# A change to a kernel

A Trainium2 kernel in raw Bass. Each change is traced through the code before it is run; then its result is given, and at the end why.

## The inputs

From the reference program:

~~~python
D_MODEL = 1024
BATCH = 1
SEQ = 256
DEPTH = 2
GRID_W = 64
CTX_LEN = 256
EPS = 1e-6
A_HEADS = 4
A_HEAD_DIM = 128
A_WIDTH = A_HEADS * A_HEAD_DIM
SHORT_CONV_W = 5
DELTA_CHUNK = 64
B_Q_HEADS = 8
B_KV_HEADS = 2
B_HEAD_DIM = 64
B_GROUP = B_Q_HEADS // B_KV_HEADS
B_WIDTH = B_Q_HEADS * B_HEAD_DIM
B_KV_WIDTH = B_KV_HEADS * B_HEAD_DIM
ROPE_AXIS_PAIRS = B_HEAD_DIM // 4
ROPE_THETA = 10000.0
Q_BLOCK = 128
OFF_Z_A = 3 * A_WIDTH
OFF_BA_A = OFF_Z_A + A_WIDTH
OFF_Q_B = OFF_BA_A + 4 * A_HEADS
OFF_K_B = OFF_Q_B + B_WIDTH
OFF_V_B = OFF_K_B + B_KV_WIDTH
HYB_IN_WIDTH = OFF_V_B + B_KV_WIDTH
MIX_WIDTH = A_WIDTH + B_WIDTH
CONF_WIDTH = D_MODEL
CONF_KERNEL = 31
FFN_HIDDEN = ((8 * D_MODEL + 3 * 256 - 1) // (3 * 256)) * 256
N_EVEN = (DEPTH + 1) // 2
N_ODD = DEPTH // 2
F32 = jnp.float32
DEPTH_2 = 4
N_MIXERS = 3
ALPHA = (2.0 * DEPTH_2) ** 0.25
BETA = (8.0 * DEPTH_2) ** -0.25
LN_EPS = 1e-5
HEAD_NORM_EPS = 1e-6
HGRN_EXPAND = 128
HGRN_DK = HGRN_EXPAND
def setup_inputs(seed=0):
    out = dict(first_inputs(seed))
    for name, value in second_inputs(seed + 1).items():
        if name != "x":
            out[name + "_2"] = value
    return out
def setup_inputs(seed=0):
    import zlib
    import numpy as np
    out = dict(_drawn_inputs(seed))
    spreads = {}
    factors = {'g_ffn_post': 2.836,
     'hyb_out_norm': 3.832,
     'hyb_q_norm': 8.0,
     'hyb_k_norm': 8.0,
     'conf_b_in': 8.0,
     'conf_dw_b': 5.493,
     'conf_ln_g': 3.162,
     'conf_ln_b': 8.0,
     'conf_b_out': 5.935,
     'hgrn_norm_w_2': 8.0,
     'hgrn_lb_logits_2': 6.299,
     'mlstm_norm_w_2': 8.0,
     's5_a_re_2': 64.0,
     's5_a_im_2': 63.272,
     's5_log_dt_2': 64.0,
     's5_b_re_2': 64.0,
     's5_b_im_2': 64.0,
     's5_c_re_2': 64.0,
     's5_c_im_2': 64.0}
    for name, (base, spread) in spreads.items():
        noise = np.random.default_rng([zlib.crc32(name.encode()), seed]).standard_normal(out[name].shape)
        drawn = base * np.exp(spread * noise) if base else spread * noise
        out[name] = __import__('jax').numpy.asarray(drawn.astype(out[name].dtype))
    for name, factor in factors.items():
        out[name] = (out[name] * factor).astype(out[name].dtype)
    return out
~~~

## The kernel

This version passes the check below. Parts that the changes do not touch are left out, as marked.

~~~python
from contextlib import ExitStack
import numpy as np
# ... lines 3 to 8 stand in the diff
AXX = mybir.AxisListType.X
P = 128
D = 1024
KC = D // P
T = 256
TT = T // P
FFN = 2816
FC = FFN // P
# ... lines 17 to 23 stand in the diff
B_PAIRS = 4
# ... lines 25 to 63 left out
def columns_of(table):
    at, out = 0, {}
# ... lines 66 to 69 left out
VEC_AT, VEC_N = columns_of(VECTORS)
CONST_AT, CONST_N = columns_of(CONSTANTS)
class Signal:
    def __init__(self, sem):
        self.sem, self.count = sem, 0
    def events(self, n):
        first = self.count + 1
        self.count += n
        return [(self.sem, first + i) for i in range(n)]
    def event(self):
        return self.events(1)[0]
class Chain:
    def __init__(self, eng, sem):
        self.eng, self.sem, self.count = eng, sem, 0
    def link(self, ins):
        self.count += 1
        ins.then_inc(self.sem, 1)
        self.eng.wait_ge(self.sem, self.count)
class Job:
# ... lines 89 to 108 stand in the diff
        self.nc = nc
        def sb(name, shape, dt=F32):
            return ctx.enter_context(nc.sbuf_tensor(name, shape, dt))
# ... lines 112 to 117 stand in the diff
        self.mod = sb("modulation", [P, COND, 2])
# ... lines 119 to 125 stand in the diff
        self.used = sem("slab_used")
        self.consts_loaded = sem("consts_loaded")
        self.act_chain = sem("act_chain")
        self.dve_chain = sem("dve_chain")
        self.pool_chain = sem("pool_chain")
        self.bank_full = [Signal(sem(f"bank{i}_full")) for i in range(BANKS)]
        self.bank_free = [Signal(sem(f"bank{i}_free")) for i in range(BANKS)]
        self.last_free = [None] * BANKS
# ... lines 134 to 140 stand in the diff
    def counter(self, name):
        if name not in self.counters:
            self.counters[name] = Signal(self.sem(name))
        return self.counters[name]
    def job(self, free=None):
        b = self.jobs % BANKS
        self.jobs += 1
        job = Job(self.psum[:, b, :], self.last_free[b], self.bank_full[b].event(),
                  free or self.bank_free[b].event())
        self.last_free[b] = job.free
        return job
    def take(self, n):
        return [self.job() for _ in range(n)]
    def v(self, name, i=0, n=1, rows=P):
        at = VEC_AT[name][0] + i
        return self.vec[0:rows, at:at + n]
    def c(self, name, i=0, n=None, rows=P):
        at, size = CONST_AT[name]
        n = size if n is None else n
        return self.const[0:rows, at + i:at + i + n]
    def area(self, at, *shape):
        n = 1
        for s in shape:
            n *= s
        assert at + n <= self.work_n, (at, shape)
        flat = self.work[:, at:at + n]
        if len(shape) == 1:
            return flat
        if len(shape) == 2:
            return flat.rearrange("p (a b) -> p a b", b=shape[1])
        return flat.rearrange("p (a b c) -> p a b c", b=shape[1], c=shape[2])
def over_chunks(ap, n):
    return ap.unsqueeze(1).broadcast_to([ap.shape[0], n, ap.shape[1]])
# ... lines 174 to 176 left out
class Stage:
    def __init__(self, core):
        self.k = core
        self.setup()
# ... lines 181 to 187 left out
        pass
# ... lines 189 to 199 stand in the diff
        self.silu_ready = self.k.counter("silu_ready").events(2)
# ... lines 201 to 212 left out
class Modulation(Stage):
    def __init__(self, core, layer):
        self.layer = layer
# ... lines 216 to 221 stand in the diff
        k = self.k
        pe.wait_ge(*k.silu_ready)
# ... lines 224 to 230 stand in the diff
                                      start=(c == 0), stop=(c == KC - 1))
        mm.then_inc(self.job.full[0], 1)
    def vector(self, dve):
        k, chain = self.k, self.k.dve
        dve.wait_ge(*self.job.full)
        bias = k.v("b_mod", self.layer * COND, COND).unsqueeze(2).broadcast_to([P, COND, 2])
# ... lines 237 to 239 left out
        def gain(i, part, name, cond, add):
# ... lines 241 to 250 left out
def root_inverse(act, chain, out, sums, eps, free=None):
    ins = act.activation(out, sums, ACT.Ln, bias=eps)
    if free is None:
        chain.link(ins)
    else:
# ... lines 256 to 264 stand in the diff
        self.sq = k.area(AT_SQ, KC, T)
        self.rs = k.area(AT_RS, T)
# ... lines 267 to 272 stand in the diff
        for c in range(KC):
            act.wait_ge(*self.x_ready[c])
            act.activation(self.sq[:, c, :], self.x[:, c, :], ACT.Square).then_inc(self.squared[c][0], 1)
        act.wait_ge(*self.job.full)
        if self.root_free:
# ... lines 278 to 283 stand in the diff
            pe.wait_ge(*self.squared[c])
            mm = pe.matmul(self.job.ap[:, 0:T], self.k.c("mean"), self.sq[:, c, :],
                           start=(c == 0), stop=(c == KC - 1))
        mm.then_inc(self.job.full[0], 1)
# ... lines 288 to 301 stand in the diff
        k = self.k
        self.y = k.area(AT_Y, KC, T)
        self.sq = k.area(AT_SQ, KC, T)
        self.rs = k.area(AT_RS, T)
# ... lines 306 to 316 left out
            self.centred = k.counter("centred").event()
# ... lines 318 to 324 stand in the diff
        k = self.k
        out = job.ap[:, tiles * T:(tiles + 1) * T]
# ... lines 327 to 342 stand in the diff
            begin(pe, job)
# ... lines 344 to 359 left out
    def scalar(self, act):
# ... lines 361 to 366 stand in the diff
                    b = self.bias[:, c:c + 1] if self.bias is not None else 0.0
                    ins = act.activation(self.y[:, c, :], job.ap[:, t * T:(t + 1) * T], ACT.Identity, bias=b)
# ... lines 369 to 374 left out
            root_inverse(act, k.act, self.rs, self.sum_job.ap[:, 0:T], k.eps[:, 0:1], self.sum_job.free)\
                .then_inc(self.root[0], 1)
# ... lines 377 to 396 stand in the diff
                dve.scalar_tensor_tensor(k.h[:, c, :], self.y[:, c, :], self.rms_gain[:, c:c + 1], k.h[:, c, :],
                                         ALU.mult, ALU.add).then_inc(self.h_new[c][0], 1)
            dve.wait_ge(*self.h_new[-1])
# ... lines 400 to 405 stand in the diff
                dve.wait_ge(*self.gate_used[c])
                dve.scalar_tensor_tensor(self.y[:, c, :], k.h[:, c, :], ALPHA, self.y[:, c, :], ALU.mult, ALU.add)\
# ... lines 408 to 413 stand in the diff
# ... lines 414 to 416 left out
        dve.tensor_copy(self.rs, self.sum_job.ap[:, 0:T]).then_inc(self.sum_job.free[0], 1)
# ... lines 418 to 425 stand in the diff
        dve.wait_ge(*self.h_new[-1])
class GateUp(Stage):
    def __init__(self, core, x, x_ready):
        self.x, self.x_ready = x, x_ready
# ... lines 430 to 464 stand in the diff
# ... lines 465 to 489 left out
class HybridProjection(Stage):
    def setup(self):
        k = self.k
        self.a = k.area(H_A, KC, T2)
        self.norms = [PreNorm(k, k.area(H_END, KC, T), [(k.consts_loaded, 64)] * KC, self.a[:, :, 0:T],
                              k.coef[:, 1, :], k.mod[:, 0:KC, 1]),
                      PreNorm(k, k.h[:, :, :], k.h_ready, self.a[:, :, T:T2],
                              k.coef[:, 0, :], k.mod[:, 0:KC, 0])]
        self.gate_jobs = k.take(2)
        self.beta = k.area(H_GATE, T2)[0:8, :]
        self.g = k.area(H_GATE + T2, T2)[0:8, :]
        self.g_abs = k.area(H_GATE + 2 * T2, T2)[0:8, :]
        lat = slice(T, T2)
        q, kk, v = k.area(H_Q, A_HEADS, T), k.area(H_K, A_HEADS, T2), k.area(H_V, A_HEADS, T2)
        z, qb = k.area(H_Z, A_HEADS, T), k.area(H_QB, B_PAIRS, T)
        every = slice(0, T2)
        self.chunks = [(q[:, h, :], lat, "conv") for h in range(4)] + [(kk[:, h, :], every, "conv") for h in range(4)]
# ... lines 507 to 512 stand in the diff
# ... lines 513 to 523 left out
        self.normed = k.counter("head_normed").events(len(self.heads))
        self.turn_jobs = k.take(5)
        self.turned = k.counter("rope_done").events(5)
        self.sq = k.area(AT_SQ, 2, T2)
        self.rs = k.area(AT_SQ + 2 * T2, 2, T2)
        k.hyb = self
    def tensor(self, pe):
        k = self.k
# ... lines 532 to 535 left out
        for job, name in zip(self.gate_jobs, ("hyb_beta_w", "hyb_g_w")):
            begin(pe, job)
            w = k.v(name, 0, KC * 8).rearrange("p (k c) -> p k c", k=KC)
            for c in range(KC):
                mm = pe.matmul(job.ap[0:8, 0:T2], w[:, c, :], self.a[:, c, :], start=(c == 0), stop=(c == KC - 1))
            mm.then_inc(job.full[0], 1)
# ... lines 542 to 548 stand in the diff
# ... lines 549 to 576 left out
        k.act.link(act.activation(self.g_abs, self.g_abs, ACT.Exp, scale=-1.0))
        act.activation(self.g_abs, self.g_abs, ACT.Ln, bias=k.eps[0:8, 2:3]).then_inc(self.gate_exp[0], 1)
# ... lines 579 to 583 left out
        for n, (job, (x, tokens, kind)) in enumerate(zip(self.jobs, self.chunks)):
# ... lines 585 to 597 left out
        for i, (x, _, scale) in enumerate(self.heads):
# ... lines 599 to 677 left out
        self.out_ready = k.counter("attention_out").events(n // 2)
# ... lines 679 to 765 left out
        self.job = k.job(self.turned)
# ... lines 767 to 769 left out
        self.ready = k.counter("delta_columns").event()
# ... lines 771 to 804 left out
    def __init__(self, core, seq):
        self.seq = seq
        super().__init__(core)
# ... lines 808 to 829 left out
        self.x_ready = k.counter("inverse_x").events(4 * len(LEVELS))
# ... lines 831 to 871 left out
        for i, (job, src) in enumerate(zip(self.tok_jobs, (self.kf, self.kf, self.vf, self.vf))):
# ... lines 873 to 972 left out
        for i, job in enumerate(self.tok_jobs):
# ... lines 974 to 1122 left out
    def __init__(self, core, delta):
        self.delta = delta
        super().__init__(core)
# ... lines 1126 to 1130 left out
        self.sq = k.area(H_V, TT, A_HEADS, P)
        self.jobs = k.take(TT)
        self.root = k.counter("readout_root").events(TT)
        self.ready = k.counter("readout_ready").events(TT)
# ... lines 1135 to 1178 left out
class ConformerIn(Stage):
    def __init__(self, core, x, x_ready):
        self.x, self.x_ready = x, x_ready
        super().__init__(core)
    def setup(self):
        k = self.k
# ... lines 1185 to 1190 stand in the diff
        self.conv_ready = k.counter("conf_conv").events(KC)
        self.jobs = [k.job(e) for e in self.ready]
    def tensor(self, pe):
# ... lines 1194 to 1200 stand in the diff
                        pe.wait_ge(*self.x_ready[c])
                    mm = k.weights.matmul(pe, job.ap[:, half * T:(half + 1) * T],
# ... lines 1203 to 1205 left out
    def scalar(self, act):
        k = self.k
        for j, job in enumerate(self.jobs):
# ... lines 1209 to 1211 left out
            act.activation(self.gate[:, j % 2, :], job.ap[:, T:2 * T], ACT.Sigmoid,
                           bias=k.v("conf_b_in", KC + j)).then_inc(self.gated[j][0], 1)
# ... lines 1214 to 1235 left out
class ConformerNorm(Stage):
    def __init__(self, core, x, x_ready):
        self.x, self.x_ready = x, x_ready
        super().__init__(core)
    def setup(self):
        k = self.k
        self.sq, self.rs = k.area(AT_SQ, KC, T), k.area(AT_RS, T)
# ... lines 1243 to 1247 left out
        self.scaled = k.counter("conf_scaled").event()
        self.ready = k.counter("conf_act").events(KC)
        self.root_free, k.root_free = k.root_free, self.scaled
    def tensor(self, pe):
        for job, src, ready in ((self.mean_job, self.x, self.x_ready), (self.var_job, self.sq, self.squared)):
# ... lines 1253 to 1257 left out
    def scalar(self, act):
# ... lines 1259 to 1266 left out
        for c in range(KC):
            act.activation(self.x[:, c, :], self.x[:, c, :], ACT.Silu, bias=k.v("conf_ln_b", c),
                           scale=k.v("conf_ln_g", c)).then_inc(self.ready[c][0], 1)
# ... lines 1270 to 1278 left out
def conformer(k):
    a = k.area(AT_A, KC, T)
    pre = PreNorm(k, k.h[:, :, :], k.h_ready, a, k.coef[:, 0, :], k.mod[:, 0:KC, 0])
    conv = ConformerIn(k, a, pre.ready)
    norm = ConformerNorm(k, conv.conv, conv.conv_ready)
    return [pre, conv, norm, OutProjection(k, conv.conv, norm.ready, KC, rms_gain=k.coef[:, 2, :],
                                           bias=k.v("conf_b_out", 0, KC))]
MIXERS["conformer"] = conformer
M_OUT = AT_A
# ... lines 1288 to 1293 left out
M_ATT = M_E + 2 * KC * T
# ... lines 1295 to 1316 stand in the diff
class HgrnIn(Stage):
    def __init__(self, core, layer):
        self.layer = layer
        super().__init__(core)
# ... lines 1321 to 1326 stand in the diff
        self.q_ready = k.counter("mixer_q").events(4)
# ... lines 1328 to 1330 left out
        self.jobs = [k.job(e) for e in self.q_ready + self.f_taken + self.v_ready + self.g_ready]
# ... lines 1332 to 1341 left out
        self.ready = k.counter("decay_cumulated").event()
# ... lines 1343 to 1351 stand in the diff
            act.wait_ge(*self.bound_shift)
# ... lines 1353 to 1355 left out
        for j in range(4):
            act.wait_ge(*self.jobs[j].full)
            act.activation(self.q[:, 2 * j:2 * j + 2, :], pair(self.jobs[j]), ACT.Silu).then_inc(self.q_ready[j][0], 1)
# ... lines 1359 to 1363 left out
        k.act.link(act.activation(self.kk, self.raw, ACT.Sigmoid, scale=-1.0))
        k.act.link(act.activation(self.soft, self.raw, ACT.Abs))
        k.act.link(act.activation(self.soft, self.soft, ACT.Exp, scale=-1.0))
        act.activation(self.soft, self.soft, ACT.Ln, bias=k.eps[:, 2:3]).then_inc(self.log1p[0], 1)
# ... lines 1368 to 1431 left out
class HgrnAttention(Stage):
    def __init__(self, core, src):
        self.src = src
        super().__init__(core)
# ... lines 1436 to 1439 left out
        self.att = k.area(M_ATT, HEADS, 3, P)
# ... lines 1441 to 1444 left out
        self.jobs = []
# ... lines 1446 to 1449 left out
        self.out_ready = k.counter("mixer_out_copied").events(4)
        self.sq_ready = k.counter("mixer_out_squared").events(4)
        self.out_jobs = [k.job(e) for e in self.sq_ready]
        self.sum_jobs = k.take(4)
        self.root = k.counter("mixer_root").events(4)
        self.ready = k.counter("mixer_ready").events(4)
# ... lines 1456 to 1482 left out
        for j, job in enumerate(self.out_jobs):
# ... lines 1484 to 1491 left out
        for j, job in enumerate(self.sum_jobs):
# ... lines 1493 to 1502 left out
        sq = self.e[:, 0, :].rearrange("p (c t) -> p c t", t=T)
        for j, job in enumerate(self.out_jobs):
# ... lines 1505 to 1507 left out
        for j, job in enumerate(self.sum_jobs):
# ... lines 1509 to 1549 left out
        rs = self.e[:, 0, :].rearrange("p (c t) -> p c t", t=T)
        gain = k.v("hgrn_norm_w", 1 if self.src.layer else 0)
# ... lines 1552 to 1558 left out
    def take(self, dve, l):
        k = self.k
        at = 0 if l == 0 else 2 + 4 * (l - 1)
        if l == 0:
            dve.wait_ge(*self.cleared)
        for j, job in enumerate(self.jobs[l]):
# ... lines 1565 to 1576 left out
            ins.then_inc(self.taken[at + j][0], 1)
            if l == len(H_LEVELS) - 1:
                dve.wait_ge(*self.taken[at + j])
def hgrn(layer):
    def make(k):
# ... lines 1582 to 1588 stand in the diff
# ... lines 1589 to 1592 left out
L_SQ = M_K
L_ROWS = M_B
class MlstmIn(Stage):
# ... lines 1596 to 1601 stand in the diff
# ... lines 1602 to 1606 left out
        self.jobs = [k.job(e) for e in self.qk_taken + self.v_ready + self.o_ready]
# ... lines 1608 to 1614 left out
    def tensor(self, pe):
        k = self.k
        for job, name in zip(self.gate_jobs, ("mlstm_i_w", "mlstm_f_w")):
            begin(pe, job)
            w = k.v(name, 0, KC * 8).rearrange("p (k c) -> p k c", k=KC)
            for c in range(KC):
# ... lines 1621 to 1629 stand in the diff
# ... lines 1630 to 1689 left out
class MlstmAttention(Stage):
    def __init__(self, core, src):
        self.src = src
        super().__init__(core)
# ... lines 1694 to 1696 left out
        self.att = k.area(M_ATT, HEADS, 3, P)
        self.dt = k.area(L_DT, 2, 3 * P)
        self.den, self.en = k.area(L_DEN, 2, T), k.area(L_EN, 2, T)
        self.sq = k.area(L_SQ, KC, T)
# ... lines 1701 to 1706 left out
        self.h_ready = k.counter("mlstm_h").events(n)
# ... lines 1708 to 1717 left out
        self.ready = k.counter("mixer_ready").events(4)
    def tensor(self, pe):
        k, src = self.k, self.src
# ... lines 1721 to 1748 left out
        sq = k.area(L_SQ, KC * T)
        for j, job in enumerate(self.sum_jobs):
# ... lines 1751 to 1771 left out
        sq = k.area(L_SQ, KC * T)
        for j, job in enumerate(self.sum_jobs):
# ... lines 1774 to 1776 left out
        for j, job in enumerate(self.sum_jobs):
# ... lines 1778 to 1782 left out
    def vector(self, dve):
        k, chain = self.k, self.k.dve
        for h in range(HEADS + 1):
# ... lines 1786 to 1797 left out
            if h < HEADS:
                dve.wait_ge(*self.exp[h])
                dve.wait_ge(*self.score_jobs[h].full)
                att = self.att[:, h, :, :].rearrange("p a b -> p (a b)")
# ... lines 1802 to 1815 left out
    def divide(self, dve, h):
# ... lines 1817 to 1822 left out
        dve.tensor_tensor(self.out[:, h, :], self.nd_jobs[h].ap[:, 0:T], den, ALU.mult)\
           .then_inc(self.h_ready[h][0], 1)
def mlstm(k):
# ... lines 1826 to 1832 stand in the diff
# ... lines 1833 to 1839 left out
class S5In(Stage):
# ... lines 1841 to 1846 stand in the diff
        self.loaded = k.counter("s5_matrices_loaded")
# ... lines 1848 to 1850 left out
# ... lines 1851 to 1857 stand in the diff
            act.wait_ge(*e)
        act.dma_start(k.area(S_BC, 4096), k.s5_bc).then_inc(self.loaded.sem, 16)
# ... lines 1860 to 1872 left out
        mult, add, sub = ALU.mult, ALU.add, ALU.subtract
# ... lines 1874 to 1915 left out
    for part in (PI_1, PI_2, PI_3):
# ... lines 1917 to 1920 left out
    def __init__(self, core, src):
        self.src = src
        super().__init__(core)
# ... lines 1924 to 1935 left out
        self.h_ready = k.counter("s5_state").events(n)
        self.y_ready = k.counter("s5_y").events(KC)
        self.ready = k.counter("mixer_ready_act").events(KC)
# ... lines 1939 to 2034 left out
# ... lines 2035 to 2041 stand in the diff
    a = k.area(AT_A, KC, T)
    for name in which:
# ... lines 2044 to 2053 stand in the diff
def program(nc, stream, vec, const, x, ctx_x, s5_bc, out, which):
    n_slabs = stream.shape[0]
    with ExitStack() as ctx:
        k = Core(nc, ctx, vec, const)
        k.eps = ctx.enter_context(nc.sbuf_tensor("epsilons", [P, 4], F32))
# ... lines 2059 to 2062 left out
        eps_ready = k.sem("eps_ready")
        block = ctx.enter_context(nc.Block())
        @block.sync
        def _(sp):
            sp.dma_start(k.const[:, :], const).then_inc(k.consts_loaded, 16)
            sp.dma_start(k.vec[:, :], vec).then_inc(k.consts_loaded, 16)
            sp.dma_start(k.h[:, :, :], x).then_inc(k.consts_loaded, 16)
# ... lines 2070 to 2076 stand in the diff
            sp.dma_start(out, k.h[:, :, :]).then_inc(stored, 16)
            sp.wait_ge(stored, 16)
# ... lines 2079 to 2169 left out
    for part, (wb, wc) in enumerate(((i["s5_b_re_2"][0], i["s5_c_re_2"][0]), (i["s5_b_im_2"][0], i["s5_c_im_2"][0]))):
# ... lines 2171 to 2228 left out
~~~

## The check

Each version is built for the chip and then run in the instruction-level simulator with its race detector on. The run must end, and the outputs must be finite and agree with the reference within bounds. A version can fail by a data race, a semaphore race, a deadlock, NaN or inf, wrong values, a read of memory that it has not written, or a refusal by the build. The simulator fills memory that was never written with NaN and refuses most reads of bytes that still belong to an earlier tile.

## Change 1, to the kernel above

~~~diff
--- before.py
+++ after.py
@@ -3,6 +3,7 @@
 import concourse.bass as bass
 from concourse import mybir
 F32 = mybir.dt.float32
+F32R = mybir.dt.float32r
 U32 = mybir.dt.uint32
 ALU = mybir.AluOpType
 ACT = mybir.ActivationFunctionType
@@ -17,7 +18,8 @@
 COND = 6 * D // P
 SLAB = 2048
 SLAB_TILES = SLAB // P
-RING = 9
+RING = 5
+SPLITS = 2
 BANK = 512
 BANKS = 8
 A_HEADS = 4
@@ -89,20 +91,66 @@
     def __init__(self, ap, before, full, free):
         self.ap, self.before, self.full, self.free = ap, before, full, free
 class Weights:
-    def __init__(self, ring, loaded, used):
-        self.ring, self.loaded, self.used = ring, loaded, used
+    def __init__(self, ring, parts, loaded, used, rounded, split):
+        self.ring, self.parts, self.loaded, self.used = ring, parts, loaded, used
+        self.rounded, self.split_done = rounded, split
         self.at, self.release = 0, False
+        self.split_slabs = []
+        self.count = 0
+        self.rounded_to = self.split_to = 0
+    def reserve(self, n, split):
+        first = self.count
+        if split:
+            self.split_slabs += range(first, first + n)
+        self.count += n
+        return first
     def next(self, pe):
-        pe.wait_ge(self.loaded[self.at % RING], 16 * (self.at // RING + 1))
-        self.release = self.at > 0
-        slab = self.ring[:, self.at % RING, :]
+        i = self.at
+        self.release = i > 0
         self.at += 1
-        return slab
+        if i in self.split_slabs:
+            s = self.split_slabs.index(i)
+            pe.wait_ge(self.split_done, s + 1)
+            return self.parts[:, s % SPLITS, 0, :], self.parts[:, s % SPLITS, 1, :]
+        pe.wait_ge(self.loaded[i % RING], 16 * (i // RING + 1))
+        return self.ring[:, i % RING, :],
+    def free(self, i):
+        if i in self.split_slabs:
+            return self.split_done, self.split_slabs.index(i) + 1
+        return self.used, i + 1
+    def round_through(self, act, last):
+        while self.rounded_to < len(self.split_slabs) and self.split_slabs[self.rounded_to] <= last:
+            s = self.rounded_to
+            i = self.split_slabs[s]
+            act.wait_ge(self.loaded[i % RING], 16 * (i // RING + 1))
+            if s >= SPLITS:
+                act.wait_ge(self.used, self.split_slabs[s - SPLITS] + 1)
+            for half in range(2):
+                cols = slice(half * SLAB // 2, (half + 1) * SLAB // 2)
+                act.activation(self.parts[:, s % SPLITS, 0, cols], self.ring[:, i % RING, cols], ACT.Identity)\
+                   .then_inc(self.rounded, 1)
+            self.rounded_to += 1
+    def split_through(self, dve, last):
+        while self.split_to < len(self.split_slabs) and self.split_slabs[self.split_to] <= last:
+            s = self.split_to
+            i = self.split_slabs[s]
+            for half in range(2):
+                cols = slice(half * SLAB // 2, (half + 1) * SLAB // 2)
+                dve.wait_ge(self.rounded, 2 * s + half + 1)
+                ins = dve.tensor_tensor(self.parts[:, s % SPLITS, 1, cols], self.ring[:, i % RING, cols],
+                                        self.parts[:, s % SPLITS, 0, cols].bitcast(F32), ALU.subtract)
+            ins.then_inc(self.split_done, 1)
+            self.split_to += 1
     def matmul(self, pe, *args, **kw):
         mm = pe.matmul(*args, **kw)
         if self.release:
             mm.then_inc(self.used, 1)
             self.release = False
+        return mm
+    def product(self, pe, out, w, x, start, stop):
+        terms = [(w[0], x[0])] if len(w) == 1 else [(w[0], x[0]), (w[0], x[1]), (w[1], x[0])]
+        for i, (a, b) in enumerate(terms):
+            mm = self.matmul(pe, out, a, b, start=start and i == 0, stop=stop and i == len(terms) - 1)
         return mm
 class Core:
     def __init__(self, nc, ctx, vec_dram, const_dram):
@@ -112,6 +160,7 @@
         def sem(name):
             return ctx.enter_context(nc.semaphore(name))
         self.ring = sb("weight_ring", [P, RING, SLAB])
+        weight_parts = sb("weight_parts", [P, SPLITS, 2, SLAB], F32R)
         self.vec = sb("vectors", [P, VEC_N])
         self.const = sb("constants", [P, CONST_N])
         self.h = sb("residual", [P, KC, T])
@@ -119,7 +168,12 @@
         self.coef = sb("modulation_gains", [P, 5, KC])
         self.silu_c = sb("silu_cond", [P, KC, 2])
         self.work_n = 25600
-        self.work = sb("work", [P, self.work_n])
+        with nc.sbuf_tensor("work", [P, self.work_n], F32) as work:
+            self.work = work
+        self.x_parts = sb("input_parts", [P, 2, KC, T], F32R)
+        sb("work_middle", [P, AT_PARTS - 2 * KC * T])
+        self.hid_parts = sb("hidden_parts", [P, 2, FC, T], F32R)
+        sb("work_rest", [P, self.work_n - AT_PARTS - 2 * KC * T - 2 * FC * T])
         self.cols = sb("columns", [P, 12, 32])
         self.psum = ctx.enter_context(nc.psum_tensor("psum", [P, BANKS, BANK], F32))
         self.loaded = [sem(f"slab_loaded{i}") for i in range(RING)]
@@ -134,7 +188,8 @@
         self.jobs = 0
         self.counters = {}
         self.sem = sem
-        self.weights = Weights(self.ring, self.loaded, self.used)
+        self.weights = Weights(self.ring, weight_parts, self.loaded, self.used, sem("slab_rounded"),
+                               sem("slab_split"))
         self.vec_dram, self.const_dram = vec_dram, const_dram
         self.root_free = None
         self.h_ready = None
@@ -189,11 +244,12 @@
     def gpsimd(self, pool):
         pass
 AT_A = 0
-AT_Y = AT_A + KC * T
-AT_SQ = AT_Y + KC * T
-AT_RS = AT_SQ + KC * T
+AT_SQ = AT_A + KC * T
+AT_Y = AT_SQ + KC * T
+AT_RS = AT_Y + KC * T
 AT_HID = AT_RS + 2 * T
-AT_TMP = AT_HID + FC * T
+AT_HID_NEW = AT_HID
+AT_PARTS = AT_HID + 2 * T
 class Start(Stage):
     def setup(self):
         self.k.h_ready = [(self.k.consts_loaded, 64)] * KC
@@ -216,6 +272,7 @@
         super().__init__(core)
     def setup(self):
         self.job = self.k.job()
+        self.k.weights.reserve(COND // 2, False)
         self.ready = self.k.counter("modulation_ready").event()
         self.k.mod_ready = self.ready
     def tensor(self, pe):
@@ -224,7 +281,7 @@
         begin(pe, self.job)
         for n in range(COND):
             if n % 2 == 0:
-                slab = k.weights.next(pe).rearrange("p (k c) -> p k c", k=KC)
+                slab = k.weights.next(pe)[0].rearrange("p (k c) -> p k c", k=KC)
             for c in range(KC):
                 mm = k.weights.matmul(pe, self.job.ap[:, 2 * n:2 * n + 2],
                                       slab[:, c, (n % 2) * P:(n % 2 + 1) * P], k.silu_c[:, c, :],
@@ -256,9 +313,25 @@
         ins.then_inc(free[0], 1)
         act.wait_ge(*free)
     return act.activation(out, out, ACT.Exp, scale=-0.5)
+def round_normed(act, hi, x, gain, shift, hi_ready):
+    for c in range(KC):
+        act.activation(hi[:, c, :], x[:, c, :], ACT.Identity, scale=gain[:, c:c + 1], bias=shift[:, c:c + 1])\
+           .then_inc(hi_ready[c][0], 1)
+def split_normed(k, dve, out, parts, x, gain, shift, hi_ready, ready, out_ready=None):
+    out_ready = out_ready or k.counter("normed_whole").events(KC)
+    for c in range(KC):
+        dve.tensor_scalar(out[:, c, :], x[:, c, :], gain[:, c:c + 1], shift[:, c:c + 1], ALU.mult, ALU.add)\
+           .then_inc(out_ready[c][0], 1)
+    for c in range(KC):
+        dve.wait_ge(*out_ready[c])
+        dve.wait_ge(*hi_ready[c])
+        dve.tensor_tensor(parts[1][:, c, :], out[:, c, :], parts[0][:, c, :].bitcast(F32), ALU.subtract)\
+           .then_inc(ready[c][0], 1)
+    dve.wait_ge(*ready[-1])
 class PreNorm(Stage):
-    def __init__(self, core, x, x_ready, out, gain, shift):
+    def __init__(self, core, x, x_ready, out, gain, shift, split=False):
         self.x, self.x_ready, self.out, self.gain, self.shift = x, x_ready, out, gain, shift
+        self.split = split
         super().__init__(core)
     def setup(self):
         k = self.k
@@ -267,6 +340,11 @@
         self.squared = k.counter("squared").events(KC)
         self.job = k.job()
         self.root = k.counter("root_ready").event()
+        self.next_slab = k.weights.count
+        if self.split:
+            self.hi_ready = k.counter("input_rounded").events(KC)
+            self.scaled = k.counter("norm_scaled").event()
+            self.parts = k.x_parts[:, 0], k.x_parts[:, 1]
         self.ready = k.counter("normed_ready").events(KC)
         self.root_free, k.root_free = k.root_free, self.ready[-1]
     def scalar(self, act):
@@ -278,6 +356,10 @@
             act.wait_ge(*self.root_free)
         root_inverse(act, self.k.act, self.rs, self.job.ap[:, 0:T], self.k.eps[:, 0:1], self.job.free)\
             .then_inc(self.root[0], 1)
+        self.k.weights.round_through(act, self.next_slab)
+        if self.split:
+            act.wait_ge(*self.scaled)
+            round_normed(act, self.parts[0], self.out, self.gain, self.shift, self.hi_ready)
     def tensor(self, pe):
         begin(pe, self.job)
         for c in range(KC):
@@ -288,14 +370,22 @@
     def vector(self, dve):
         k = self.k
         dve.wait_ge(*self.root)
+        if self.split:
+            dve.tensor_tensor(self.out, self.x, over_chunks(self.rs, KC), ALU.mult).then_inc(self.scaled[0], 1)
+            dve.wait_ge(*self.scaled)
+            split_normed(k, dve, k.area(AT_PARTS, KC, T), self.parts, self.out, self.gain, self.shift, self.hi_ready,
+                         self.ready)
+            k.weights.split_through(dve, self.next_slab)
+            return
         k.dve.link(dve.tensor_tensor(self.out, self.x, over_chunks(self.rs, KC), ALU.mult))
         for c in range(KC):
             dve.tensor_scalar(self.out[:, c, :], self.out[:, c, :], self.gain[:, c:c + 1],
                               self.shift[:, c:c + 1], ALU.mult, ALU.add).then_inc(self.ready[c][0], 1)
         dve.wait_ge(*self.ready[-1])
 class OutProjection(Stage):
-    def __init__(self, core, x, x_ready, chunks, rms_gain=None, bias=None, ln=None, glu=False):
-        self.x, self.x_ready, self.chunks = x, x_ready, chunks
+    def __init__(self, core, x, x_ready, chunks, rms_gain=None, bias=None, ln=None, glu=False, split=False):
+        self.x, self.x_ready, self.chunks = x if isinstance(x, tuple) else (x,), x_ready, chunks
+        self.split = split
         self.rms_gain, self.bias, self.ln, self.glu = rms_gain, bias, ln, glu
         super().__init__(core)
     def setup(self):
@@ -318,7 +408,18 @@
         if self.glu:
             self.gated = k.counter("out_gate").events(KC)
         self.root = k.counter("root_ready").event()
+        slabs = (2 if self.glu else 1) * self.chunks * KC // SLAB_TILES
+        self.slab0 = k.weights.reserve(slabs, len(self.x) == 2)
+        self.next_slab = k.weights.count
+        self.last_slab = [self.slab0 + (j + 1) * slabs // len(self.out_jobs) - 1 +
+                          (1 if (j + 1) * slabs % len(self.out_jobs) else 0) for j in range(len(self.out_jobs))]
         self.h_new = k.counter("residual_ready").events(KC)
+        if self.split:
+            self.scaled = k.counter("norm_scaled").event()
+            self.hi_ready = k.counter("input_rounded").events(KC)
+            self.parts = k.x_parts[:, 0], k.x_parts[:, 1]
+            self.parts_ready = k.counter("normed_ready").events(KC)
+            k.parts_ready = self.parts_ready
         k.h_ready = self.h_new
         self.root_free, k.root_free = k.root_free, self.h_new[-1]
     def columns(self, pe, job, n, tiles):
@@ -327,16 +428,16 @@
         for c in range(self.chunks):
             if self.chunks == KC:
                 if n % 2 == 0 and c == 0:
-                    self.slab = k.weights.next(pe).rearrange("p (k c) -> p k c", k=KC)
-                w = self.slab[:, c, (n % 2) * P:(n % 2 + 1) * P]
+                    self.slab = [s.rearrange("p (k c) -> p k c", k=KC) for s in k.weights.next(pe)]
+                w = [s[:, c, (n % 2) * P:(n % 2 + 1) * P] for s in self.slab]
             else:
                 i = n * self.chunks + c
                 if i % SLAB_TILES == 0:
-                    self.slab = k.weights.next(pe).rearrange("p (t c) -> p t c", c=P)
-                w = self.slab[:, i % SLAB_TILES, :]
+                    self.slab = [s.rearrange("p (t c) -> p t c", c=P) for s in k.weights.next(pe)]
+                w = [s[:, i % SLAB_TILES, :] for s in self.slab]
             if n == 0:
                 pe.wait_ge(*self.x_ready[c])
-            mm = k.weights.matmul(pe, out, w, self.x[:, c, :], start=(c == 0), stop=(c == self.chunks - 1))
+            mm = k.weights.product(pe, out, w, [x[:, c, :] for x in self.x], c == 0, c == self.chunks - 1)
         return mm
     def tensor(self, pe):
         for j, job in enumerate(self.out_jobs):
@@ -361,6 +462,7 @@
         k = self.k
         if self.ln is None:
             for j, job in enumerate(self.out_jobs):
+                k.weights.round_through(act, self.last_slab[j] + 1)
                 act.wait_ge(*job.full)
                 for t in range(2):
                     c = 2 * j + t
@@ -377,20 +479,28 @@
             return
         if self.glu:
             for c, job in enumerate(self.out_jobs):
+                k.weights.round_through(act, self.last_slab[c] + 1)
                 act.wait_ge(*job.full)
                 if c >= 2:
                     act.wait_ge(*self.gate_used[c - 2])
                 act.activation(self.gate[:, c % 2, :], job.ap[:, T:2 * T], ACT.Sigmoid)\
                    .then_inc(self.gated[c][0], 1)
+        k.weights.round_through(act, self.next_slab)
         act.wait_ge(*self.centred)
         for c in range(KC):
             act.activation(self.sq[:, c, :], self.y[:, c, :], ACT.Square).then_inc(self.y_squared[c][0], 1)
         act.wait_ge(*self.var_job.full)
         root_inverse(act, k.act, self.rs, self.var_job.ap[:, 0:T], k.eps[:, 1:2], self.var_job.free)\
             .then_inc(self.root[0], 1)
+        if self.split:
+            act.wait_ge(*self.scaled)
+            gain, shift = (k.v(n, self.ln * KC, KC) for n in ("ln_g", "ln_b"))
+            round_normed(act, self.parts[0], self.y, gain, shift, self.hi_ready)
     def vector(self, dve):
         k = self.k
         if self.ln is None:
+            for last in self.last_slab:
+                k.weights.split_through(dve, last + 1)
             dve.wait_ge(*self.root)
             k.dve.link(dve.tensor_tensor(self.y, self.y, over_chunks(self.rs, KC), ALU.mult))
             for c in range(KC):
@@ -400,6 +510,7 @@
             return
         if self.glu:
             for c, job in enumerate(self.out_jobs):
+                k.weights.split_through(dve, self.last_slab[c] + 1)
                 dve.wait_ge(*self.gated[c])
                 dve.tensor_tensor(self.y[:, c, :], job.ap[:, 0:T], self.gate[:, c % 2, :], ALU.mult)\
                    .then_inc(self.gate_used[c][0], 1)
@@ -408,6 +519,7 @@
                    .then_inc(self.y_ready[c][0], 1)
         else:
             for j, job in enumerate(self.out_jobs):
+                k.weights.split_through(dve, self.last_slab[j] + 1)
                 dve.wait_ge(*job.full)
                 for t in range(2):
                     c = 2 * j + t
@@ -418,8 +530,13 @@
         dve.wait_ge(*self.sum_job.free)
         dve.tensor_tensor(self.y, self.y, over_chunks(self.rs, KC), ALU.subtract).then_inc(self.centred[0], 1)
         dve.wait_ge(*self.root)
+        gain, shift = (k.v(n, self.ln * KC, KC) for n in ("ln_g", "ln_b"))
+        if self.split:
+            dve.tensor_tensor(self.y, self.y, over_chunks(self.rs, KC), ALU.mult).then_inc(self.scaled[0], 1)
+            dve.wait_ge(*self.scaled)
+            split_normed(k, dve, k.h, self.parts, self.y, gain, shift, self.hi_ready, self.parts_ready, self.h_new)
+            return
         k.dve.link(dve.tensor_tensor(self.y, self.y, over_chunks(self.rs, KC), ALU.mult))
-        gain, shift = (k.v(n, self.ln * KC, KC) for n in ("ln_g", "ln_b"))
         for c in range(KC):
             dve.tensor_scalar(k.h[:, c, :], self.y[:, c, :], gain[:, c:c + 1], shift[:, c:c + 1],
                               ALU.mult, ALU.add).then_inc(self.h_new[c][0], 1)
@@ -430,35 +547,47 @@
         super().__init__(core)
     def setup(self):
         k = self.k
-        self.hid = k.area(AT_HID, FC, T)
+        self.hid = k.area(AT_HID_NEW, 2, T)
+        self.parts = k.hid_parts[:, 0], k.hid_parts[:, 1]
+        self.slab0 = k.weights.reserve(FC, True)
         self.silu = k.counter("gate_ready").events(FC)
+        self.whole = k.counter("hidden_whole").events(FC)
+        self.rounded = k.counter("hidden_rounded").events(FC)
         self.ready = k.counter("hidden_ready").events(FC)
-        self.jobs = [k.job(free) for free in self.ready]
+        self.jobs = [k.job(free) for free in self.whole]
     def tensor(self, pe):
         k = self.k
         for j, job in enumerate(self.jobs):
             begin(pe, job)
-            slab = k.weights.next(pe).rearrange("p (k c) -> p k c", k=KC)
+            slab = [s.rearrange("p (k c) -> p k c", k=KC) for s in k.weights.next(pe)]
             for half in range(2):
                 for c in range(KC):
                     if j == 0:
                         pe.wait_ge(*self.x_ready[c])
-                    mm = k.weights.matmul(pe, job.ap[:, half * T:(half + 1) * T],
-                                          slab[:, c, half * P:(half + 1) * P], self.x[:, c, :],
-                                          start=(c == 0), stop=(c == KC - 1))
+                    mm = k.weights.product(pe, job.ap[:, half * T:(half + 1) * T],
+                                           [s[:, c, half * P:(half + 1) * P] for s in slab],
+                                           [x[:, c, :] for x in self.x], c == 0, c == KC - 1)
             mm.then_inc(job.full[0], 1)
     def scalar(self, act):
         for j, job in enumerate(self.jobs):
+            self.k.weights.round_through(act, self.slab0 + j + 1)
             act.wait_ge(*job.full)
-            act.activation(self.hid[:, j, :], job.ap[:, 0:T], ACT.Silu).then_inc(self.silu[j][0], 1)
+            if j >= 2:
+                act.wait_ge(*self.ready[j - 2])
+            act.activation(self.hid[:, j % 2, :], job.ap[:, 0:T], ACT.Silu).then_inc(self.silu[j][0], 1)
     def vector(self, dve):
         for j, job in enumerate(self.jobs):
+            self.k.weights.split_through(dve, self.slab0 + j + 1)
             dve.wait_ge(*self.silu[j])
-            dve.tensor_tensor(self.hid[:, j, :], self.hid[:, j, :], job.ap[:, T:2 * T], ALU.mult)\
-               .then_inc(self.ready[j][0], 1)
+            hid, (hi, lo) = self.hid[:, j % 2, :], (part[:, j, :] for part in self.parts)
+            dve.tensor_tensor(hid, hid, job.ap[:, T:2 * T], ALU.mult).then_inc(self.whole[j][0], 1)
+            dve.wait_ge(*self.whole[j])
+            dve.tensor_copy(hi, hid).then_inc(self.rounded[j][0], 1)
+            dve.wait_ge(*self.rounded[j])
+            dve.tensor_tensor(lo, hid, hi.bitcast(F32), ALU.subtract).then_inc(self.ready[j][0], 1)
 def feed_forward(k, x, x_ready, **residual):
     up = GateUp(k, x, x_ready)
-    return [up, OutProjection(k, up.hid, up.ready, FC, **residual)]
+    return [up, OutProjection(k, up.parts, up.ready, FC, **residual)]
 MIXERS = {}
 T2 = 2 * T
 N4 = A_HEADS * P
@@ -507,6 +636,7 @@
         self.chunks += [(v[:, h, :], every, "conv") for h in range(4)] + [(z[:, h, :], lat, "silu") for h in range(4)]
         self.chunks += [(qb[:, h, :], lat, "copy") for h in range(4)]
         self.chunks += [(k.area(H_KB, T2), every, "copy"), (k.area(H_VB, T2), every, "copy")]
+        k.weights.reserve(len(self.chunks) // 2, False)
         self.taken = k.counter("projection_taken").events(len(self.chunks))
         self.jobs = [k.job(free) for free in self.taken]
         self.pad = k.area(H_PAD, 3, SEQS, T + CONV_A - 1)
@@ -542,7 +672,7 @@
         for n, (job, (_, tokens, _)) in enumerate(zip(self.jobs, self.chunks)):
             begin(pe, job)
             if n % 2 == 0:
-                slab = k.weights.next(pe).rearrange("p (k c) -> p k c", k=KC)
+                slab = k.weights.next(pe)[0].rearrange("p (k c) -> p k c", k=KC)
             out = job.ap[:, 0:tokens.stop - tokens.start]
             for c in range(KC):
                 mm = k.weights.matmul(pe, out, slab[:, c, (n % 2) * P:(n % 2 + 1) * P], self.a[:, c, tokens],
@@ -1185,6 +1315,7 @@
         self.u = k.area(F_U, KC, T + 2 * PAD_C)
         self.conv = k.area(F_C, KC, T)
         self.gate = k.area(F_G, 2, T)
+        k.weights.reserve(KC, False)
         self.edges = k.counter("conv_edges").event()
         self.gated = k.counter("conf_gate").events(KC)
         self.ready = k.counter("conf_u").events(KC)
@@ -1194,7 +1325,7 @@
         k = self.k
         for j, job in enumerate(self.jobs):
             begin(pe, job)
-            slab = k.weights.next(pe).rearrange("p (k c) -> p k c", k=KC)
+            slab = k.weights.next(pe)[0].rearrange("p (k c) -> p k c", k=KC)
             for half in range(2):
                 for c in range(KC):
                     if j == 0:
@@ -1295,22 +1426,24 @@
 def project_columns(k, pe, x, x_ready, jobs):
     for j, job in enumerate(jobs):
         begin(pe, job)
-        slab = k.weights.next(pe).rearrange("p (k c) -> p k c", k=KC)
+        slab = [s.rearrange("p (k c) -> p k c", k=KC) for s in k.weights.next(pe)]
         for half in range(2):
             for c in range(KC):
                 if j == 0:
                     pe.wait_ge(*x_ready[c])
-                mm = k.weights.matmul(pe, job.ap[:, half * T:(half + 1) * T], slab[:, c, half * P:(half + 1) * P],
-                                      x[:, c, :], start=(c == 0), stop=(c == KC - 1))
+                mm = k.weights.product(pe, job.ap[:, half * T:(half + 1) * T],
+                                       [s[:, c, half * P:(half + 1) * P] for s in slab],
+                                       [part[:, c, :] for part in x], c == 0, c == KC - 1)
         mm.then_inc(job.full[0], 1)
 def project_tokens(k, pe, x, jobs):
     for job in jobs:
         begin(pe, job)
-        slab = k.weights.next(pe).rearrange("p (k c) -> p k c", k=KC)
+        slab = [s.rearrange("p (k c) -> p k c", k=KC) for s in k.weights.next(pe)]
         for t in range(TT):
             for c in range(KC):
-                mm = k.weights.matmul(pe, job.ap[:, t * 256:(t + 1) * 256], x[:, c, t * P:(t + 1) * P],
-                                      slab[:, c, :], start=(c == 0), stop=(c == KC - 1))
+                mm = k.weights.product(pe, job.ap[:, t * 256:(t + 1) * 256],
+                                       [part[:, c, t * P:(t + 1) * P] for part in x],
+                                       [s[:, c, :] for s in slab], c == 0, c == KC - 1)
         mm.then_inc(job.full[0], 1)
 def pair(job):
     return job.ap[:, :].rearrange("p (a t) -> p a t", a=2)
@@ -1321,6 +1454,7 @@
     def setup(self):
         k = self.k
         self.x_ready = k.h_ready
+        self.slab0 = k.weights.reserve(16, False)
         self.q, self.kk, self.b = (k.area(at, KC, T) for at in (M_Q, M_K, M_B))
         self.v, self.g = k.area(M_V, TT, D), k.area(M_G, KC, T)
         self.raw, self.soft = k.area(M_E, KC, T), k.area(M_E + KC * T, KC, T)
@@ -1343,9 +1477,9 @@
         self.small = k.cols[:, :, :].rearrange("p a b -> p (a b)")
     def tensor(self, pe):
         k = self.k
-        project_columns(k, pe, k.h, self.x_ready, self.jobs[0:8])
-        project_tokens(k, pe, k.h, self.jobs[8:12])
-        project_columns(k, pe, k.h, self.x_ready, self.jobs[12:16])
+        project_columns(k, pe, (k.h,), self.x_ready, self.jobs[0:8])
+        project_tokens(k, pe, (k.h,), self.jobs[8:12])
+        project_columns(k, pe, (k.h,), self.x_ready, self.jobs[12:16])
     def scalar(self, act):
         k = self.k
         if self.layer:
@@ -1582,7 +1716,7 @@
         src = HgrnIn(k, layer)
         att = HgrnAttention(k, src)
         ready = [att.ready[c // 2] for c in range(KC)]
-        return [src, att, OutProjection(k, k.area(M_OUT, KC, T), ready, KC, ln=6 if layer else 0)]
+        return [src, att, OutProjection(k, k.area(M_OUT, KC, T), ready, KC, ln=6 if layer else 0, split=True)]
     return make
 MIXERS["hgrn0"] = hgrn(0)
 MIXERS["hgrn1"] = hgrn(1)
@@ -1596,6 +1730,7 @@
     def setup(self):
         k = self.k
         self.x_ready = k.h_ready
+        self.slab0 = k.weights.reserve(12, False)
         self.qk, self.v, self.o = k.area(M_Q, KC, T), k.area(M_V, TT, D), k.area(M_G, KC, T)
         self.pad = k.area(L_PAD, KC, T + CONV_M - 1)
         self.rows = k.area(L_ROWS, 8, T)
@@ -1621,9 +1756,9 @@
                 pe.wait_ge(*self.x_ready[c])
                 mm = pe.matmul(job.ap[0:8, 0:T], w[:, c, :], k.h[:, c, :], start=(c == 0), stop=(c == KC - 1))
             mm.then_inc(job.full[0], 1)
-        project_columns(k, pe, k.h, self.x_ready, self.jobs[0:4])
-        project_tokens(k, pe, k.h, self.jobs[4:8])
-        project_columns(k, pe, k.h, self.x_ready, self.jobs[8:12])
+        project_columns(k, pe, (k.h,), self.x_ready, self.jobs[0:4])
+        project_tokens(k, pe, (k.h,), self.jobs[4:8])
+        project_columns(k, pe, (k.h,), self.x_ready, self.jobs[8:12])
         begin(pe, self.a_job)
         pe.wait_ge(*self.rows_ready)
         for t in range(TT):
@@ -1826,7 +1961,7 @@
     src = MlstmIn(k)
     att = MlstmAttention(k, src)
     ready = [att.ready[c // 2] for c in range(KC)]
-    return [src, att, OutProjection(k, k.area(M_OUT, KC, T), ready, KC, ln=2)]
+    return [src, att, OutProjection(k, k.area(M_OUT, KC, T), ready, KC, ln=2, split=True)]
 MIXERS["mlstm"] = mlstm
 S_U = M_Q
 S_BC = M_V
@@ -1841,6 +1976,7 @@
     def setup(self):
         k = self.k
         self.x_ready = k.h_ready
+        self.slab0 = k.weights.reserve(4, False)
         self.u = k.area(S_U, KC, T)
         self.u_ready = k.counter("s5_u").events(4)
         self.jobs = [k.job(e) for e in self.u_ready]
@@ -1851,7 +1987,7 @@
         self.sin_ready = k.counter("s5_sin").event()
         self.ready = k.counter("s5_ready").event()
     def tensor(self, pe):
-        project_columns(self.k, pe, self.k.h, self.x_ready, self.jobs)
+        project_columns(self.k, pe, (self.k.h,), self.x_ready, self.jobs)
     def scalar(self, act):
         k, c = self.k, self.k.cols
         for e in self.x_ready:
@@ -2035,7 +2171,7 @@
 def s5(k):
     src = S5In(k)
     scan = S5Scan(k, src)
-    return [src, scan, OutProjection(k, k.area(M_OUT, KC, T), scan.ready, KC, ln=4, glu=True)]
+    return [src, scan, OutProjection(k, k.area(M_OUT, KC, T), scan.ready, KC, ln=4, glu=True, split=True)]
 MIXERS["s5"] = s5
 def parts(k, which):
     out = [Start(k)]
@@ -2044,10 +2180,11 @@
         if name == "mod0" or name == "mod1":
             out.append(Modulation(k, int(name[-1])))
         elif name.startswith("ffn_rms"):
-            pre = PreNorm(k, k.h[:, :, :], k.h_ready, a, k.coef[:, 3, :], k.mod[:, 3 * KC:4 * KC, 0])
-            out += [pre] + feed_forward(k, a, pre.ready, rms_gain=k.coef[:, 4, :])
+            pre = PreNorm(k, k.h[:, :, :], k.h_ready, k.area(AT_Y, KC, T), k.coef[:, 3, :], k.mod[:, 3 * KC:4 * KC, 0],
+                          split=True)
+            out += [pre] + feed_forward(k, pre.parts, pre.ready, rms_gain=k.coef[:, 4, :])
         elif name.startswith("ffn_ln"):
-            out += feed_forward(k, k.h, k.h_ready, ln=2 * int(name[-1]) + 1)
+            out += feed_forward(k, (k.x_parts[:, 0], k.x_parts[:, 1]), k.parts_ready, ln=2 * int(name[-1]) + 1)
         else:
             out += MIXERS[name](k)
     return out
@@ -2070,7 +2207,7 @@
             sp.dma_start(k.area(H_END, KC, T), ctx_x).then_inc(k.consts_loaded, 16)
             for n in range(n_slabs):
                 if n >= RING:
-                    sp.wait_ge(k.used, n - RING + 1)
+                    sp.wait_ge(*k.weights.free(n - RING))
                 sp.dma_start(k.ring[:, n % RING, :], stream[n]).then_inc(k.loaded[n % RING], 16)
             for event in k.h_ready:
                 sp.wait_ge(*event)
~~~

### Trace

1. The hunks, in order.
- Constants: F32R added, RING 9 to 5, SPLITS = 2.
- `Weights`: slab reservation, `weight_parts` [P,2,2,2048], semaphores `slab_rounded` and `slab_split`, `round_through` on ScalarE, `split_through` on VectorE, three-term `product`.
- `Core`: `work` is opened and closed, then `input_parts`, `work_middle`, `hidden_parts`, `work_rest` and `columns` are allocated.
- AT_ offsets: SQ and Y swap, HID becomes 2T, AT_PARTS is new, AT_TMP goes.
- `Modulation`, projections, `S5In`: `reserve` and `next(pe)[0]`, or single-element tuples.
- `PreNorm`, `OutProjection`, `GateUp`: hi/lo operands and extra semaphores.
- `sp`: the reload waits on `weights.free`.

2. Ring space. Before: 9*8192 = 73728 bytes per partition. After: 5*8192 + 2*2*8192 = 40960 + 32768 = 73728. This part does not grow.

3. Semaphores of the splitter. ScalarE alone increments `rounded`, twice per split slab; VectorE waits for `2 * s + half + 1`. VectorE alone increments `split_done`, once per slab, and PE waits for s+1. `used` reaches i at the first matmul of slab i, so `used >= split_slabs[s-2]+1` means that slab's matmuls were issued and finished, because the Trainium skill states that MATMULs complete in program order. DVE and ACT queues are strict FIFO by the same skill. No wait here can be met by a different increment.

4. Can the splitter deadlock? In GateUp with j=0, ACT has rounded slab0 and slab0+1 before waiting for job 0. At j=10 it rounds slab0+11, needing `used` past slab0+9, which the first matmul of slab0+10 gives; VectorE split that slab at j=9. At j=21 it rounds the first FFN output slab, needing slab0+20 released by slab0+21, already split. In the FFN output, 8*22/16 = 11 slabs over four jobs give last slabs 2, 5, 8, 10. Job 0 needs slabs 0 to 2, and both engines prepare up to 3 first. Slab 3 needs slab 1 released by slab 2's first matmul, which does not need slab 3. The last request is slab 11, belonging to the next stage.

5. Reload. Slab n overwrites ring slot n%5 after `free(n-5)`. For a split slab that is `split_done`, after both the ACT and DVE reads; for others it is `used`. Lookahead by one never needs a slab whose slot is held by a later one. Closes.

6. Operands. hi and lo have dtype F32R and are written as F32R by ACT or DVE; the subtraction reads hi through `.bitcast(F32)`. Products pair F32R with F32R in the FFN, and F32 with F32 in mixers and modulation. Each output stays within 512 fp32 columns. The start flag is on the first term only and stop on the last.

7. PreNorm and FFN liveness. AT_A=0, AT_SQ=2048, AT_Y=4096, AT_RS=6144, AT_HID=6656, AT_PARTS=7168. `input_parts` covers 0..4096, so lo overlies `sq`; DVE writes lo after `root`, which follows the mean matmuls through `job.full`. The fp32 result at 7168..9216 overlies early `hidden_parts`, but DVE waits for `ready[-1]` before GateUp writes there. `hid` at 6656..7168 is double-buffered: ACT waits for `ready[j-2]`, and `whole` frees the bank after its last PSUM read. Closes.

8. Does swapping AT_SQ harm the hybrid stage? It has `self.a = k.area(H_A, KC, T2)` live while the second norm writes AT_SQ 2048..4096. H_A's definition is left out, so an overlap can be neither shown nor excluded.

9. Does the replacement allocation cover the old `work`? `work` has 25600 floats and is released on leaving its `with`, while `area` still addresses all of it: `assert at + n <= self.work_n`. The substitutes are:
- `input_parts`: 2*8*256 = 4096, at 0..4096.
- `work_middle`: 7168-4096 = 3072, at 4096..7168.
- `hidden_parts`: 2*22*256 = 11264, at 7168..18432.
- `work_rest`: 25600-7168-4096-11264 = 3072, at 18432..21504.
The sum is 21504, not 25600. The middle block already deducted the 4096 of `input_parts`, and `work_rest` deducts it again.

10. What takes the uncovered 4096 floats? The next allocation is `self.cols = sb("columns", [P, 12, 32])`, 384 floats, so with contiguous reuse it stands at 21504..21888 of `work`. The `epsilons` tensor [P,4], created later in `program`, follows at 21888..21892. These overlie bytes that `area` still hands out. `cols` is scratch for mixers (`self.small = k.cols...`), and `eps` is read by ACT in every `root_inverse`.

11. Is that upper part used? The H_ offsets are left out, but printed sizes in the hybrid are a 4096, q 1024, k 2048, v 2048, z 1024, qb 1024, kb and vb 1024, gates 1536, and a pad of 3*SEQS*(T+CONV_A-1). With two sequences and a five-tap convolution the pad is 1560, a total of 15384. If these areas start after the norm scratch at 6656, they end near 22040, and `H_END` plus 2048 reaches about 24088. That crosses both `cols` and `eps`. The start is inferred, so the overlap is probable rather than proved.

12. The consequence if it is used. `sp.dma_start(k.area(H_END, KC, T), ctx_x)` and hybrid writes belong to `work`, while `eps` is set and read under `eps_ready`. No printed wait relates an `eps` access to a `work` access, since each semaphore was made for separate buffers. Unordered writes and reads on the same bytes would follow.

13. Weighing. Splitter counts, reloads and FFN liveness hold. The fault is the 16 KiB per partition missing from the reserved work region, letting `columns` and `epsilons` share bytes with live scratch. The likeliest first report is a data race, ahead of wrong values. A pass would require no stage to reach past 21504 in conflict with those tensors, which the left-out offsets cannot settle.

Verdict before the run: it fails with a data race (chance of passing: 24 in 100).

### Result

The version failed with a data race.

~~~text
RaceCondition: Single-core race (core 0)
WRITE(work) without proper synchronization with prior op WRITE(epsilons) which is DVE instruction #1, but this WRITE is only synchronized with DVE instructions through #0. The current op is SDMA packets on HWDGE queue of SP (qSPDynamicHW) engines 0,1,2,3,4,5,6,7,8,9,10,11,12,13,14,15 (#3 on engine 0).
Prior Instruction I-19279 : DVE Memset out=[dt.float32@epsilons_set:[[4, 128], [1, 1]]] mode=Const constant=897988541  update:S[eps_ready]++1
Current Instruction I-55 :  SP DMACopy out=[dt.float32@work_set+19992:[[25600, 128], [1, 2048]]] in=[dt.float32@ctx_dram_set:[[2048, 128], [1, 2048]]] queue=qSPDynamicHW mode=Copy oob_is_err=True cce_op=AluOpType.bypass single_packet=False ant_dge_precooked=True  update:S[consts_loaded]+=16
~~~

## Trying a fix

Steps 9 and 10 found it. The ctx_x load writes floats 19992..22040 of `work`, covering `epsilons` at 21888..21892, set by DVE's Memset. `work_rest` must extend to 25600: AT_PARTS already contains the 2 * KC * T input floats, so its second deduction must go.

~~~diff
--- before.py
+++ after.py
@@ -174,5 +174,5 @@
         sb("work_middle", [P, AT_PARTS - 2 * KC * T])
         self.hid_parts = sb("hidden_parts", [P, 2, FC, T], F32R)
-        sb("work_rest", [P, self.work_n - AT_PARTS - 2 * KC * T - 2 * FC * T])
+        sb("work_rest", [P, self.work_n - AT_PARTS - 2 * FC * T])
         self.cols = sb("columns", [P, 12, 32])
         self.psum = ctx.enter_context(nc.psum_tensor("psum", [P, BANKS, BANK], F32))
~~~

The four blocks become 4096 + 3072 + 11264 + 7168 = 25600 floats, so `columns` and `epsilons` begin past `work`. The total grows by 16 KiB per partition, back to that of the passing kernel, since ring plus parts still take 73728 bytes. The remaining risk is the moved AT_SQ at 2048: if the left-out H_A starts at 0, the second norm's squares overlie `self.a`, and that race or clobber would show next. Chance of passing: 77 in 100.

The patched version failed with a data race.

~~~text
RaceCondition: Single-core race (core 0)
WRITE(work) without proper synchronization with prior op WRITE(work) which is Activation instruction #13, but this WRITE is only synchronized with Activation instructions through #12.
Prior Instruction I-16523 : ACT Activation wait:S[consts_loaded]>=64 out=[dt.float32@work_set+2048:[[25600, 128], [1, 256]]] in=[dt.float32@residual_set:[[2048, 128], [1, 256]], 0, 1, 0] func=ActivationFunctionType.Square  update:S[squared]++1
Current Instruction I-19295 : DVE TensorTensor wait:S[root_ready]>=1 out=[dt.float32@work_set:[[25600, 128], [512, 8], [1, 256]]] in=[dt.float32@work_set+19992:[[25600, 128], [1, 2048]], dt.float32@work_set+6144:[[25600, 128], [0, 8], [1, 256]]] op=AluOpType.mult  update:S[dve_chain]++1
~~~

### A second try, on top of the first

The first fault is gone; the risk its forecast named was real and had been hidden. The DVE multiply of the ctx_x norm writes `self.a[:, :, 0:T]`: start 0, rows 512 apart, reaching into 2048..4096. ACT's Square at `work`+2048 belongs to the second norm, which reads `residual` after `consts_loaded`; DVE's wait on `root_ready` 1 covers only the first norm. So H_A is 0 and `a` fills 0..4096. The AT_SQ/AT_Y swap put the squares inside it. Even ordered, they would spoil `a`. With the swap, `y` stays clear of `x_parts`, which fills 0..4096. Only unsplit norms need their old place, 4096, now AT_Y. `HybridProjection` has the same slip: its head `sq` and `rs`, sized 2 * T2 each, also moved onto `a`.

~~~diff
--- before.py
+++ after.py
@@ -336,5 +336,5 @@
     def setup(self):
         k = self.k
-        self.sq = k.area(AT_SQ, KC, T)
+        self.sq = k.area(AT_SQ if self.split else AT_Y, KC, T)
         self.rs = k.area(AT_RS, T)
         self.squared = k.counter("squared").events(KC)
@@ -655,6 +655,6 @@
         self.turn_jobs = k.take(5)
         self.turned = k.counter("rope_done").events(5)
-        self.sq = k.area(AT_SQ, 2, T2)
-        self.rs = k.area(AT_SQ + 2 * T2, 2, T2)
+        self.sq = k.area(AT_Y, 2, T2)
+        self.rs = k.area(AT_Y + 2 * T2, 2, T2)
         k.hyb = self
     def tensor(self, pe):
~~~

Hybrid scratch returns to 4096..6144, clear of `a` and of AT_RS at 6144, as in the passing kernel. The squares of the conformer's `PreNorm` also return there; ACT writes each chunk only after `h_new[c]`, which follows DVE's read of the earlier `y[c]`. The split norm keeps its squares at 2048, apart from its output at AT_Y. Left-out stages that name AT_SQ or AT_Y, and the split path in later stages, remain the risk. Chance of passing: 76 in 100.

The patched version passed the check.

The pass bears out both repairs together, on the simulator only (the patched version was not run on a chip). They cure both races by moving storage, with no added order. The hybrid's head `sq` and `rs` lines were not tested alone. "Even ordered, they would spoil `a`" is too wide: it holds for squares written after `a`, but squares consumed before `a` is written would do no harm. "Only unsplit norms need their old place" is too wide: the conformer's output, 0..2048, never met its squares at 2048..4096.

## Why change 1 failed

While old views of a released tensor stay in use, a later tensor that is itself accessed must not take bytes that they still use, unless waits or drains keep their conflicting uses apart. Blocks placed over the range from its start that total its full size keep, while they stay allocated, every `nc.sbuf_tensor` allocated after them off it. Before the change `work` stayed allocated as one tensor, so nothing later could share its bytes; with 21504 of 25600 floats reserved, `columns` and `epsilons` could.

The second fault has another rule: scratch may share bytes with another buffer only where waits or drains put the last use of the shared bytes by one before their first write by the other. The hybrid's `a` fills 0..4096, and its two norms run partly side by side. Before the change AT_SQ was 4096, just past `a`, so ACT could square for the second norm while DVE wrote the first norm's output. The swap took away that separation, and no wait replaced it.

On a chip. The Trainium skill's overview calls unsynchronised concurrent access to one memory a real hazard. In the first race either order destroys an epsilon or context values.

The trace in hindsight. The verdict was right, and step 9 decided it. Step 10 placed `epsilons` correctly, and step 12 named the `ctx_x` load and the missing order with `eps_ready`.

Step 11 is false in its positions. The `H_END` area starts at 19992 and ends at 22040, not "about 24088", and `a` starts at 0, not after 6656. The step marked its start as inferred, and its conclusion that the area crosses both tensors survives.

Step 12's "No printed wait relates an `eps` access to a `work` access" is too wide. ACT waits for `consts_loaded` at 64 before its first Square, and so before the `root_inverse` that reads `k.eps`, which puts that read after the `ctx_x` load. The pair without order in the report is the Memset of `epsilons` and the load.

The first run settles step 13's doubt about reaching past 21504. Step 8 asked the right question and could not close it. The second run answers it: with the first norm's output at 0 in rows of 512, `a` takes in 2048..4096, where the swap put the second norm's squares. That was a second data race, hidden behind the first, and step 13's weighing left it out.

To carry over. When a change releases one SBUF tensor and re-reserves its bytes piecewise while views of the old one stay in use, add the pieces in floats and compare them with the old size. Watch for an offset that already includes a piece being subtracted again. When it also moves a scratch offset, check every stage that uses the offset against the buffers live there, above all one whose buffer is wider than in the other stages.
